# A change to a kernel

A Trainium2 kernel in Tile. Each change is traced through the code before it is run; then its result is given, and at the end why.

## The inputs

From the reference program:

~~~python
D_MODEL = 1024
BATCH = 1
SEQ = 256
DEPTH = 1
N_MIXERS = 2
D_RNN = 1280
LRU_BLOCKS = 16
LRU_BLOCK_W = D_RNN // LRU_BLOCKS
CONV_W = 4
LRU_C = 8.0
N_HEADS = 16
N_KV_HEADS = 4
HEAD_DIM = 64
GROUP = N_HEADS // N_KV_HEADS
WINDOW = 128
ATT_BLOCK = WINDOW
Q_DIM = N_HEADS * HEAD_DIM
KV_DIM = N_KV_HEADS * HEAD_DIM
QKV_DIM = Q_DIM + 2 * KV_DIM
N_GROUPS = 4
EXPERTS_PER_GROUP = 8
N_EXPERTS = N_GROUPS * EXPERTS_PER_GROUP
TOP_K = 2
D_EXPERT = 512
MOE_BLOCK = 128
ALPHA = (2 * DEPTH) ** 0.25
BETA = (8 * DEPTH) ** -0.25
LN_EPS = 1e-5
N_REC_LAYERS = (DEPTH + N_MIXERS - 1) // N_MIXERS
N_ATT_LAYERS = DEPTH // N_MIXERS
DEPTH_2 = 2
ALPHA_2 = (2 * DEPTH_2) ** 0.25
BETA_2 = (8 * DEPTH_2) ** -0.25
N_A = (DEPTH_2 + 1) // 2
N_B = DEPTH_2 // 2
D_FF = 2816
ML_HEADS = 4
ML_DQK = D_MODEL // (2 * ML_HEADS)
ML_DV = D_MODEL // ML_HEADS
ML_QK = ML_HEADS * ML_DQK
ML_PROJ = 2 * ML_QK + 2 * D_MODEL + 4 * ML_HEADS
CHUNK = 64
N_Q_HEADS = D_MODEL // HEAD_DIM
BLOCK = 128
def setup_inputs(seed=0):
    out = dict(first_inputs(seed))
    for name, value in second_inputs(seed + 1).items():
        if name != "x":
            out[name + "_2"] = value
    return out
def setup_inputs(seed=0):
    import zlib
    import numpy as np
    out = dict(_drawn_inputs(seed))
    spreads = {}
    factors = {'rec_conv_b': 2.821,
     'rec_b_r': 34.006,
     'rec_b_i': 26.102,
     'moe_b_group': 4.853,
     'moe_b_expert': 4.93,
     'ml_norm_g_2': 26.488,
     'at_sink_2': 31.648}
    for name, (base, spread) in spreads.items():
        noise = np.random.default_rng([zlib.crc32(name.encode()), seed]).standard_normal(out[name].shape)
        drawn = base * np.exp(spread * noise) if base else spread * noise
        out[name] = __import__('jax').numpy.asarray(drawn.astype(out[name].dtype))
    for name, factor in factors.items():
        out[name] = (out[name] * factor).astype(out[name].dtype)
    return out
~~~

## The kernel

This version passes the check below. Parts that the changes do not touch are left out, as marked.

~~~python
import math
from contextlib import ExitStack
import numpy as np
import concourse.bass as bass
import concourse.tile as tile
from concourse import mybir
F32 = mybir.dt.float32
F16 = mybir.dt.float16
I32 = mybir.dt.int32
AF = mybir.ActivationFunctionType
OP = mybir.AluOpType
AX = mybir.AxisListType.X
P = 128
S = 256
D = 1024
KD = D // P
NT = S // P
D_RNN = 1280
CT = D_RNN // P
BW = 80
N_EXP = 32
CAP = 32
D_EXP = 512
D_FF = 2816
NF = D_FF // P
H = 4
DV = 256
NQ = 16
HD = 64
EPS = 1e-5
ALPHA1 = 2.0 ** 0.25
ALPHA2 = 4.0 ** 0.25
WIN = 128
BIG = 1e30
SW = 256.0
SX = 16.0
SH = 4.0
SY = 4.0
CE = 2048
RAW = 2
GATE_PAIRS = [[kt for kt in range(CT)
# ... lines 42 to 44 left out
N_PAIRS = sum(len(x) for x in GATE_PAIRS)
GATE_M_PER_CHUNK = 5
GATE_COLS = max(sum(len(x) for x in GATE_PAIRS[m:m + GATE_M_PER_CHUNK])
                for m in range(0, CT, GATE_M_PER_CHUNK)) * P
class Stream:
# ... lines 50 to 52 left out
        self.live = {"s": [], "h": []}
# ... lines 54 to 62 left out
    def add(self, ap, cols, kind, pool="s"):
        self.chunks.append((ap, cols, kind, pool))
        return len(self.chunks) - 1
    def _slot(self, pool, c, dtype):
        live = self.live[pool]
        while live and live[0][1]:
            live.pop(0)
        if len(live) >= self.cap[pool]:
            return None
        live.append([c, False])
        if pool == "s":
            return self.spool.tile([P, CE], F32, tag="w", name=f"ws{c}")
        if dtype == F32:
            return self.hpool.tile([P, CE], F32, tag="wp", name=f"wm{c}")
        return self.hpool.tile([P, 2, CE], F16, tag="wp", name=f"wp{c}")
    def _free(self, pool, c):
        for e in self.live[pool]:
            if e[0] == c:
                e[1] = True
    def loads(self):
        while self.dma_at < len(self.chunks):
            c = self.dma_at
            ap, cols, kind, pool = self.chunks[c]
            if pool == "h" and any(x[2] != "raw" for x in self.chunks[self.prep_at:c]):
                return
            t = self.given.get(pool) if pool not in self.cap else self._slot(pool, c, F32)
            if t is None:
                return
            self.stage[c] = t
            if c == self.halves:
                self.nc.sync.dma_start(t[:, :cols // 2], ap[:, :cols // 2])
                self.nc.sync.dma_start(t[:, cols // 2:cols], ap[:, cols // 2:])
            else:
                self.nc.sync.dma_start(t[:, :cols], ap)
            self.dma_at += 1
    def give(self, name, ap):
        self.given[name] = ap
        self.loads()
# ... lines 101 to 126 left out
    def pump(self, n=1):
        self.loads()
        if not self.hold:
            for _ in range(n):
                if self.prep_at >= self.limit or not self.prep_one():
                    break
        self.loads()
    def get(self, c):
        while self.prep_at <= c:
            if not self.prep_one():
                raise RuntimeError(f"chunk {c} cannot be had")
        self.loads()
        if self.chunks[c][2] == "raw":
            return self.stage[c]
        return self.pair[c]
    def done(self, c):
        if self.chunks[c][2] == "raw":
            self.stage.pop(c, None)
            if self.chunks[c][3] in self.cap:
                self._free(self.chunks[c][3], c)
        else:
            self.pair.pop(c, None)
            self._free("h", c)
class Build:
    def __init__(self, tc, ins, out, ns=7, nh=7, stages=None):
        self.tc, self.nc, self.i, self.out = tc, tc.nc, ins, out
        self.ns, self.nh = ns, nh
        self.stages = stages
    def mm3(self, ps, w, x, first, last, swap=False):
        mm = self.nc.tensor.matmul
        wh, wl = w
        xh, xl = x
        a = ((wh, xh), (wl, xh), (wh, xl))
        for n, (l, r) in enumerate(a):
            mm(ps, l, r, start=first and n == 0, stop=last and n == 2)
    def run(self):
        with ExitStack() as ctx:
            tc, nc = self.tc, self.nc
            ctx.enter_context(tc.manual_schedule())
            self.cp = ctx.enter_context(tc.tile_pool(name="cp", bufs=1))
            self.act = ctx.enter_context(tc.tile_pool(name="act", bufs=1))
            sp = ctx.enter_context(tc.tile_pool(name="sp", bufs=self.ns))
            hp = ctx.enter_context(tc.tile_pool(name="hp", bufs=self.nh))
            self.pj = ctx.enter_context(tc.tile_pool(name="pj", bufs=4, space=bass.MemoryType.PSUM))
            self.po = ctx.enter_context(tc.tile_pool(name="po", bufs=1, space=bass.MemoryType.PSUM))
# ... lines 172 to 175 left out
    def bank(self, name):
        return self.pj.tile([P, 512], F32, tag="pj", name=name)
    def plan(self):
        st, i = self.st, self.i
        self.c = {}
        def seq(key, ap, kind):
            self.c[key] = [st.add(ap[n], ap.shape[-1], kind) for n in range(ap.shape[0])]
# ... lines 183 to 192 left out
        for q in range(N_EXP // 4):
            for m, h in (("w1", 0), ("w3", 0), ("w1", 1), ("w3", 1), ("w2", 0), ("w2", 1)):
                for e in range(4):
                    self.c["moe"][q, m, h, e] = st.add(i["moe_" + m][4 * q + e, h], CE, "raw",
                                                             first[n] if n < len(first) else
                                                             cyc[(n - len(first)) % len(cyc)])
                    n += 1
        st.halves = self.c["moe"][N_EXP // 4 - 1, "w2", 1, 3]
        self.moe_first, self.moe_last = self.c["moe"][0, "w1", 0, 0], len(st.chunks) - 1
        for f in range(4):
            if f == 0:
                self.c["ffn_in", f] = [st.add(i["ffn_in"][f][j], CE, "raw" if j < RAW else SW) for j in range(NF)]
            else:
                seq(("ffn_in", f), i["ffn_in"][f], SW)
            seq(("ffn_out", f), i["ffn_out"][f], SW)
# ... lines 208 to 213 left out
                seq("at_qkv", i["at_qkv"], SW)
                seq("at_out", i["at_out"], SW)
    def const_tile(self, shape, dtype, name):
        return self.cp.tile(shape, dtype, name=name)
    def consts(self):
        nc, i = self.nc, self.i
        self.st.loads()
        jp = self.const_tile([P, P], I32, "jp")
        nc.gpsimd.iota(jp, pattern=[[1, P]], base=0, channel_multiplier=-1)
        self.ident = self.const_tile([P, P], F32, "ident")
        nc.vector.tensor_scalar(self.ident, jp, 0.0, None, op0=OP.is_equal)
        self.jp = jp
        self.rp = self.const_tile([P, 9, CT], F32, "rp")
        nc.scalar.dma_start(self.rp, i["rec_par"])
        self.lnc = self.const_tile([P, 2, 8, KD], F32, "lnc")
        nc.scalar.dma_start(self.lnc, i["ln_col"])
        self.lns = self.const_tile([P, 2, 8, KD], F32, "lns")
        nc.vector.tensor_scalar(self.lns, self.lnc, SX, None, op0=OP.mult)
        self.mhalf = self.const_tile([P, 1], F32, "mhalf")
        nc.gpsimd.memset(self.mhalf, -0.5)
        self.gb = self.const_tile([64, 2], F32, "gb")
        nc.scalar.dma_start(self.gb, i["ml_gb"])
        self.sk = self.const_tile([P, NQ // 2, 4], F32, "sk")
        self.xa = self.act.tile([P, NT, D], F32, name="xa")
        nc.scalar.dma_start(self.xa, i["x_tok"])
        self.xhl = self.act.tile([P, CE], F32, name="xhl")
        xhl = self.xhl.bitcast(F16).rearrange("p (a k s) -> p a k s", a=2, k=KD)
        self.xh, self.xl = xhl[:, 0], xhl[:, 1]
        self.rr = self.act.tile([P, NT, D], F32, name="rr")
    def ln_rows(self, n):
        t = self.act.tile([P, 2, D], F32, tag="lnr", name=f"lnr{n}")
        self.nc.gpsimd.dma_start(t, self.i["ln_row"][n:n + 1].to_broadcast([P, 2, D]))
        self.lnr = t
    def rstd(self, out, var, eps):
        nc = self.nc
        nc.gpsimd.tensor_scalar_add(out, var, eps)
        nc.gpsimd.tensor_tensor(out, out, self.mhalf.to_broadcast(list(out.shape)), op=OP.pow)
    def ln_a(self, n, tt, src, rc):
        nc = self.nc
        r = self.rr[:, tt]
        mv = self.ln_stats(n, tt, r, [
            lambda h=h: nc.vector.scalar_tensor_tensor(r[:, h * 512:(h + 1) * 512], self.xa[:, tt, h * 512:(h + 1) * 512],
                                                       rc, src[h], op0=OP.mult, op1=OP.add) for h in range(2)])
        return r, mv
    def ln_stats(self, n, tt, r, make):
        nc = self.nc
        stt = self.act.tile([P, 2, 6], F32, tag="bst", bufs=2, name=f"bst{n}_{tt}")
        mv = self.act.tile([P, 3], F32, tag="mv", bufs=2, name=f"mv{n}_{tt}")
        for m in make:
            m()
        for h in range(2):
            nc.vector.bn_stats(stt[:, h], r[:, h * 512:(h + 1) * 512])
        nc.vector.bn_aggr(mv[:, 0:2], stt)
        return mv
    def ln_z(self, z, r, mv, eps):
        self.rstd(mv[:, 2:3], mv[:, 1:2], eps)
        for h in range(2):
            s = slice(h * 512, (h + 1) * 512)
            self.nc.vector.tensor_scalar(z[:, s], r[:, s], mv[:, 0:1], mv[:, 2:3], op0=OP.subtract, op1=OP.mult)
        return z
    def ln_t(self, n, tt, z, split=True, defer=False):
        nc = self.nc
        tab = self.lns if split else self.lnc
        xs = self.act.tile([P, KD, P], F32, tag="xs", bufs=2, name=f"xs{n}_{tt}")
        t0 = tt * P
        ps = [self.po.tile([P, 512], F32, tag=f"po{tt}{h}", name=f"lt{n}_{tt}{h}") for h in range(2)]
        def high(h):
            ks = slice(4 * h, 4 * h + 4)
            nc.scalar.activation(self.xh[:, ks, t0:t0 + P], xs[:, ks, :], AF.Copy)
        for h in range(2):
            for k in range(4):
                kk = 4 * h + k
                nc.tensor.transpose(ps[h][:, k * P:(k + 1) * P], z[:, kk * P:(kk + 1) * P], self.ident)
        for h in range(2):
            for k in range(4):
                kk = 4 * h + k
                src, g, b = ps[h][:, k * P:(k + 1) * P], tab[:, 0, n, kk:kk + 1], tab[:, 1, n, kk:kk + 1]
                if k == 3:
                    nc.scalar.activation(xs[:, kk, :], src, AF.Identity, scale=g, bias=b)
                else:
                    nc.vector.tensor_scalar(xs[:, kk, :], src, g, b, op0=OP.mult, op1=OP.add)
            if split and not defer:
                high(h)
        def lows():
            for h in range(2):
                ks = slice(4 * h, 4 * h + 4)
                nc.vector.tensor_tensor(self.xl[:, ks, t0:t0 + P], xs[:, ks, :], self.xh[:, ks, t0:t0 + P],
                                        op=OP.subtract)
        def both():
            high(0)
            high(1)
            lows()
        if defer:
            return xs, both
        if split:
            lows()
        return xs
    def ln_x(self, tt, z):
        nc = self.nc
        nc.gpsimd.tensor_tensor(self.xa[:, tt], z, self.lnr[:, 0], op=OP.mult)
        nc.gpsimd.tensor_tensor(self.xa[:, tt], self.xa[:, tt], self.lnr[:, 1], op=OP.add)
    def ln_final(self, tt, r, mv, eps):
        nc = self.nc
        self.rstd(mv[:, 2:3], mv[:, 1:2], eps)
        sl = [slice(h * 512, h * 512 + 512) for h in range(2)]
        for s in sl:
            nc.vector.scalar_tensor_tensor(r[:, s], r[:, s], mv[:, 0:1], self.lnr[:, 0, s], op0=OP.subtract, op1=OP.mult)
        for n, s in enumerate(sl):
            nc.vector.scalar_tensor_tensor(r[:, s], r[:, s], mv[:, 2:3], self.lnr[:, 1, s], op0=OP.mult, op1=OP.add)
            (nc.sync, nc.scalar)[n].dma_start(self.out[tt * P:(tt + 1) * P, s], r[:, s])
    def x3(self, k, ts=slice(0, S)):
        return self.xh[:, k, ts], self.xl[:, k, ts]
    def wpair(self, t, a, b):
        return t[:, 0, a:b], t[:, 1, a:b]
    def out_proj(self, n, key, yh, yl, nk, scale, alpha, fill, split=True, final=False, order=None, hooks={}):
        nc, st = self.nc, self.st
        ids = self.c[key]
        lead = min(6, nk - 1)
        po = [[self.po.tile([P, 512], F32, tag=f"po{t}{h}", name=f"po{n}_{t}{h}") for h in range(2)] for t in range(2)]
        used = {}
        def step(t, k):
            c = ids[k // 2]
            w = st.get(c)
            o = (k % 2) * D
            for h in range(2):
                self.mm3(po[t][h], (yh[:, k, t * P:(t + 1) * P], yl[:, k, t * P:(t + 1) * P]),
                         self.wpair(w, o + h * 512, o + h * 512 + 512), k == 0, k == nk - 1)
            used[c] = used.get(c, 0) + 1
            if used[c] == 4:
                st.done(c)
            if t == 0 or used[c] == 4:
                st.pump(2)
        rc, eps = alpha * scale, EPS * scale * scale
        if order is None:
            order = [(0, k) for k in range(lead)]
            for k in range(lead, nk):
                order += [(0, k), (1, k - lead)]
        for m, (t, k) in enumerate(order):
            if m in hooks:
                hooks[m]()
            if m == len(order) - 4:
                st.hold = True
            step(t, k)
        rest = [k for k in range(nk) if (1, k) not in order]
        r0, mv0 = self.ln_a(n, 0, po[0], rc)
        if final:
            self.ln_final(0, r0, mv0, eps)
            for k in rest:
                step(1, k)
            r1, mv1 = self.ln_a(n, 1, po[1], rc)
            self.ln_final(1, r1, mv1, eps)
            return
        z0 = self.ln_z(r0, r0, mv0, eps)
        for k in rest[:-2]:
            step(1, k)
        xs0 = self.ln_t(n, 0, z0, split)
        self.ln_x(0, z0)
        step(1, nk - 2)
        step(1, nk - 1)
        r1, mv1 = self.ln_a(n, 1, po[1], rc)
        z1 = self.ln_z(r1, r1, mv1, eps)
        fill(0, 0, xs0)
        st.hold = False
        st.pump(1)
        xs1 = self.ln_t(n, 1, z1, split)
        self.ln_x(1, z1)
        fill(0, 1, xs0)
        fill(1, 0, xs1)
        fill(1, 1, xs1)
    def rglru(self):
        nc, st, i = self.nc, self.st, self.i
        with ExitStack() as ctx:
            wk = ctx.enter_context(self.tc.tile_pool(name="rg", bufs=2))
            xc = wk.tile([P, CT, S], F32, bufs=1, name="xc")
            aa = wk.tile([P, CT, S], F32, bufs=1, name="aa")
            vv = wk.tile([P, CT, S], F32, bufs=1, name="vv")
            mm_ = wk.tile([P, CT, S], F32, bufs=1, name="mm_")
            self.ln_rows(0)
            self.router_consts()
            cw, cb, br, bi, lam = 0, 4, 5, 6, 7
            xw = st.get(self.c["x"][0]).rearrange("p (k s) -> p k s", k=KD)
            for h in range(2):
# ... lines 396 to 401 left out
            def proj(key, m, pump=True):
                c = self.c[key][m // 2]
                w = st.get(c)
                p = self.bank(f"pr{key}{m}")
                for k in range(KD):
                    a = ((m % 2) * KD + k) * P
                    self.mm3(p[:, :S], self.wpair(w, a, a + P), xp(k), k == 0, k == KD - 1)
                if m % 2:
                    st.done(c)
                    if pump:
                        st.pump(2)
                return p
            st.get(self.c["rec_in_r"][0])
            rp = self.rp
            g = wk.tile([P, 6, CT], F32, bufs=1, name="rgp")
# ... lines 417 to 424 left out
            xrp = [wk.tile([P, S + 4], F32, bufs=1, name=f"xrp{n}") for n in range(3)]
# ... lines 426 to 429 left out
            def gate(m):
                c = self.c["gates"][m // GATE_M_PER_CHUNK]
                w = st.get(c)
                n0 = sum(len(GATE_PAIRS[q]) for q in range(m - m % GATE_M_PER_CHUNK, m))
                p = self.bank(f"pg{m}")
                for gi in range(2):
                    cc = self.c["gates"][gi * 2 + m // GATE_M_PER_CHUNK]
# ... lines 437 to 444 left out
                tr = wk.tile([P, S], F32, name=f"tr{m}", tag="tr")
                ti = wk.tile([P, S], F32, name=f"ti{m}", tag="ti")
# ... lines 447 to 454 left out
            def conv(m, p):
                t = xrp[m % 3]
                nc.scalar.activation(t[:, 3:3 + S], p[:, :S], AF.Copy, scale=inv)
                x = xc[:, m]
                nc.vector.tensor_scalar(x, t[:, 0:S], rp[:, cw, m:m + 1], rp[:, cb, m:m + 1], op0=OP.mult, op1=OP.add)
                for k in range(1, 4):
                    nc.vector.scalar_tensor_tensor(x, t[:, k:k + S], rp[:, cw + k, m:m + 1], x, op0=OP.mult, op1=OP.add)
# ... lines 462 to 472 left out
            def gelu(m):
                gl[m] = wk.tile([P, S], F32, name=f"gl{m}", tag="tr")
                nc.scalar.activation(gl[m], ps.pop(m)[:, :S], AF.Gelu_apprx_tanh, scale=inv)
            yb = {}
            def mix(m):
                nc.vector.tensor_tensor(vv[:, m], vv[:, m], mm_[:, m], op=OP.mult)
                nc.vector.tensor_tensor_scan(vv[:, m], aa[:, m], vv[:, m], 0.0, op0=OP.mult, op1=OP.add)
                yb[m] = wk.tile([P, S], F32, name=f"yy{m}", tag="ti")
                nc.vector.scalar_tensor_tensor(yb[m], vv[:, m], 0.5 * SY, gl[m], op0=OP.mult, op1=OP.mult)
                nc.scalar.activation(yh[:, m], yb[m], AF.Copy)
            def low(m):
                nc.vector.tensor_tensor(yl[:, m], yb[m], yh[:, m], op=OP.subtract)
# ... lines 485 to 497 left out
            low(CT - 1)
            self.logits = self.bank("logits")
            self.xs = {}
            def fill(tt, part, xs):
                self.xs[tt] = xs
                if part == 1:
                    return
                for k in range(KD):
                    nc.tensor.matmul(self.logits[:, tt * 36:tt * 36 + 36], xs[:, k], self.wr[:, k], start=k == 0,
                                     stop=k == KD - 1)
            self.wr = self.act.tile([P, KD, 36], F32, name="wr")
            nc.scalar.dma_start(self.wr, i["moe_r"])
            self.out_proj(0, "rec_out", yh, yl, CT, SY * SW, ALPHA1, fill, split=False)
    def softplus(self, pool, z, shape, name):
        nc = self.nc
        t = [pool.tile(shape, F32, bufs=1, name=f"{name}{n}") for n in range(4)]
        self.log1pexp(t, z)
        nc.vector.scalar_tensor_tensor(t[3], z, 0.0, t[2], op0=OP.max, op1=OP.add)
        return t[3]
    def log1pexp(self, t, z):
        nc = self.nc
        V = nc.vector
# ... lines 520 to 529 left out
    def router_consts(self):
        nc = self.nc
        V = nc.vector
        T = lambda shape, name: self.cp.tile(shape, F32, name=name)
# ... lines 534 to 547 left out
    def router(self, wk):
        nc = self.nc
        T = lambda shape, name: wk.tile(shape, F32, bufs=1, name=name)
        V = nc.vector
        jf, jm, ones = self.jf, self.jm, self.ones
        L = T([P, NT, 36], "L")
        V.tensor_tensor(L, self.logits[:, :72].rearrange("p (t n) -> p t n", t=NT),
                        self.rb[:, None, :].to_broadcast([P, NT, 36]), op=OP.add)
        G = L[:, :, 0:4]
        def first_max(x, n, o, name):
            m, f, c = T([P, NT, 1], name + "m"), T([P, NT, 1], name + "f"), T([P, NT, n], name + "c")
            V.tensor_reduce(m, x, axis=AX, op=OP.max)
            for t in range(NT):
                V.scalar_tensor_tensor(c[:, t], x[:, t], m[:, t], jm[:, 0:n], op0=OP.is_equal, op1=OP.mult)
            V.tensor_reduce(f, c, axis=AX, op=OP.min)
            for t in range(NT):
                V.tensor_scalar(o[:, t], jm[:, 0:n], f[:, t], None, op0=OP.is_equal)
            return m
        go = T([P, NT, 4], "go")
        gm = first_max(G, 4, go, "g")
        M = T([P, 3, NT, 32], "M")
        X = T([P, NT, 32], "X")
# ... lines 570 to 576 left out
        V.tensor_tensor(M[:, 2], M[:, 0], M[:, 1], op=OP.add)
        p = self.bank("rank")
        nc.tensor.matmul(p[:, 0:32], self.tri, M[:, 2, 0], start=True, stop=True)
        nc.tensor.matmul(p[:, 32:64], ones, M[:, 2, 0], start=True, stop=False)
# ... lines 581 to 587 left out
        R = p[:, 0:64].rearrange("p (t e) -> p t e", t=NT)
# ... lines 589 to 593 left out
        slot = T([P, NT, 2], "slot")
# ... lines 595 to 599 left out
        def gates():
            gg = T([P, NT, 1], "gg")
            V.tensor_reduce(gg, ge, axis=AX, op=OP.add)
            V.reciprocal(gg, gg)
            V.tensor_scalar(gt[:, :, 0:1], gt[:, :, 1:2], 1.0, None, op0=OP.add)
            V.reciprocal(gt[:, :, 0:1], gt[:, :, 0:1])
            V.tensor_tensor(gt[:, :, 0:1], gt[:, :, 0:1], gg, op=OP.mult)
            V.tensor_tensor(gt[:, :, 1:2], gt[:, :, 1:2], gt[:, :, 0:1], op=OP.mult)
        def spill():
# ... lines 609 to 615 left out
            V.tensor_tensor(gov, gov, gov2, op=OP.add)
            pf = self.bank("flag")
            nc.tensor.matmul(pf[:, 0:1], ones, cnt, start=True, stop=True)
            flag = wk.tile([P, 1], I32, bufs=1, name="flag")
# ... lines 620 to 622 left out
    def moe(self, fill):
        nc, st, i = self.nc, self.st, self.i
        V = nc.vector
        with ExitStack() as ctx:
            wk = ctx.enter_context(self.tc.tile_pool(name="mo", bufs=2))
            flat = lambda t: t.rearrange("p a b -> p (a b)")
            acc = wk.tile([P, NT, D], F32, bufs=1, name="acc")
            yb = wk.tile([P, 2, D], F32, bufs=1, name="yb")
            hx = wk.tile([P, 4, D_EXP], F32, bufs=1, name="hx")
            slot, gt, gates, spill = self.router(wk)
            lnr = self.act.tile([P, 2, D], F32, tag="lnr", name="lnrw")
            for n, t in (("hx", flat(hx)), ("acc", flat(acc)), ("xhl", self.xhl), ("y", flat(yb)), ("r", flat(self.rr)),
                         ("lnr", flat(lnr))):
                st.give(n, t)
            nq = N_EXP // 4
            jq = self.jq
            sq = wk.tile([P, nq, NT, 2], F32, bufs=1, name="sq")
            for q in range(nq):
                V.tensor_scalar(sq[:, q], slot, float(-P * q), None, op0=OP.add)
            nc.scalar.dma_start(self.sk, i["at_sink"].to_broadcast([P, NQ // 2, 4]))
            def select(q):
                oh = wk.tile([P, NT, P], F32, name=f"oh{q}", tag="oh")
                og = wk.tile([P, NT, P], F32, name=f"og{q}", tag="og")
                t2 = wk.tile([P, NT, P], F32, name=f"ot{q}", tag="ot")
                for t in range(NT):
                    V.tensor_scalar(og[:, t], jq, sq[:, q, t, 0:1], None, op0=OP.is_equal)
                    V.tensor_scalar(t2[:, t], jq, sq[:, q, t, 1:2], None, op0=OP.is_equal)
                V.tensor_tensor(oh, og, t2, op=OP.add)
                xg = wk.tile([P, KD, P], F32, name=f"xg{q}", tag="xg")
                for h in range(2):
                    p = self.bank(f"xg{q}_{h}")
                    for k in range(4):
                        kk = 4 * h + k
                        for t in range(NT):
                            nc.tensor.matmul(p[:, k * P:(k + 1) * P], self.xa[:, t, kk * P:(kk + 1) * P], oh[:, t],
                                             start=t == 0, stop=t == NT - 1)
                    V.tensor_copy(xg[:, 4 * h:4 * h + 4], p.rearrange("p (k s) -> p k s", k=4))
                if q == 0:
                    gates()
                for t in range(NT):
                    V.tensor_scalar(og[:, t], og[:, t], gt[:, t, 0:1], None, op0=OP.mult)
                    V.scalar_tensor_tensor(og[:, t], t2[:, t], gt[:, t, 1:2], og[:, t], op0=OP.mult, op1=OP.add)
                p = self.bank(f"st{q}")
                for t in range(NT):
                    nc.tensor.transpose(p[:, t * P:(t + 1) * P], og[:, t], self.ident)
                sT = wk.tile([P, S], F32, name=f"sT{q}", tag="sT")
                nc.scalar.activation(sT, p[:, :S], AF.Copy)
                return xg, sT
            def quad_in(q, xg):
                hp = {}
                for m in ("w1", "w3"):
                    hp[m] = self.bank(f"h{m}{q}")
                for h in range(2):
                    for m in ("w1", "w3"):
                        ws = [st.get(self.c["moe"][q, m, h, e]) for e in range(4)]
                        for k in range(4):
                            for e in range(4):
                                r = slice(e * CAP, (e + 1) * CAP)
                                nc.tensor.matmul(hp[m][r, :], xg[:, 4 * h + k, r], ws[e][:, k * 512:(k + 1) * 512],
                                                 start=h == 0 and k == 0, stop=h == 1 and k == 3)
                        for e in range(4):
                            st.done(self.c["moe"][q, m, h, e])
                        st.loads()
                hd = hx[:, q % 2]
                nc.scalar.activation(hd, hp["w1"], AF.Silu)
                V.tensor_tensor(hd, hd, hp["w3"], op=OP.mult)
                return hd
            def quad_t(q, hd):
                p = self.bank(f"ht{q}")
                for k in range(4):
                    nc.tensor.transpose(p[:, k * P:(k + 1) * P], hd[:, k * P:(k + 1) * P], self.ident)
                hT = hx[:, 2 + q % 2].rearrange("p (k s) -> p k s", k=4)
                nc.scalar.activation(hT, p.rearrange("p (k s) -> p k s", k=4), AF.Copy)
                return hT
            def quad_out(q, hT, sT):
                yp = [self.po.tile([P, 512], F32, tag=f"po0{n}", name=f"yp{q}_{n}") for n in range(2)]
                for h in range(2):
                    ws = [st.get(self.c["moe"][q, "w2", h, e]) for e in range(4)]
                    if q == nq - 1 and h == 1:
                        steps = [[(e, k) for e in (0, 1)] for k in (0, 1)] + [[(2, 0)], [(2, 1), (3, 0)], [(3, 1)]]
                    else:
                        steps = [[(e, k) for e in range(4)] for k in range(2)]
                    for step in steps:
                        for n in range(2):
                            for e, k in step:
                                r = slice(e * CAP, (e + 1) * CAP)
                                nc.tensor.matmul(yp[n][r, :], hT[:, 2 * h + k, r],
                                                 ws[e][:, k * D + n * 512:k * D + n * 512 + 512],
                                                 start=h == 0 and k == 0, stop=h == 1 and k == 1)
                    for e in range(4):
                        st.done(self.c["moe"][q, "w2", h, e])
                    st.loads()
                y = yb[:, q % 2]
                for n in range(2):
                    nc.scalar.activation(y[:, n * 512:(n + 1) * 512], yp[n], AF.Copy)
                return y
            def combine_mm(q, y, sT, t, n):
                last = q == nq - 1
                c = self.po.tile([P, 512], F32, tag=f"po{1 - t if last else 1}{n}", name=f"cb{q}_{t}{n}")
                nc.tensor.matmul(c, sT[:, t * P:(t + 1) * P], y[:, n * 512:(n + 1) * 512], start=True, stop=True)
                return c
            def combine_add(c, t, n):
                s = slice(n * 512, (n + 1) * 512)
                V.tensor_tensor(acc[:, t, s], acc[:, t, s], c, op=OP.add)
            def combine(q, y, sT):
                for t in range(NT):
                    for n in range(2):
                        combine_add(combine_mm(q, y, sT, t, n), t, n)
            nxt = select(0)
            prev = None
            for q in range(nq):
                xg, sT = nxt
                hd = quad_in(q, xg)
                if q + 1 < nq:
                    nxt = select(q + 1)
                if prev:
                    combine(*prev)
                hT = quad_t(q, hd)
                if q == nq - 1:
                    st.limit = len(st.chunks)
                prev = (q, quad_out(q, hT, sT), sT)
                if q == 0:
                    V.tensor_scalar(acc, self.xa, ALPHA1, None, op0=OP.mult)
                    gov, flag = spill()
                    self.overflow(wk, acc, hx, yb, gov, flag)
                if q == 3:
                    self.ln_rows(1)
            st.hold = True
            c = {(t, n): combine_mm(*prev, t, n) for t in range(NT) for n in range(2)}
            stt = wk.tile([P, NT, 2, 6], F32, bufs=1, name="mst")
            mv = wk.tile([P, NT, 3], F32, bufs=1, name="mmv")
            def stat(t, n):
                combine_add(c[t, n], t, n)
                V.bn_stats(stt[:, t, n], acc[:, t, n * 512:(n + 1) * 512])
            def agg(t):
                V.bn_aggr(mv[:, t, 0:2], stt[:, t])
                self.rstd(mv[:, t, 2:3], mv[:, t, 1:2], EPS)
            def norm(t):
                for n in range(2):
                    s = slice(n * 512, (n + 1) * 512)
                    V.tensor_scalar(self.rr[:, t, s], acc[:, t, s], mv[:, t, 0:1], mv[:, t, 2:3], op0=OP.subtract,
                                    op1=OP.mult)
            stat(0, 0)
            stat(0, 1)
            agg(0)
            stat(1, 0)
            norm(0)
            stat(1, 1)
            agg(1)
            xs0, split0 = self.ln_t(1, 0, self.rr[:, 0], defer=True)
            norm(1)
            for part in range(RAW):
                fill(0, part, xs0)
            xs1, split1 = self.ln_t(1, 1, self.rr[:, 1], defer=True)
            for t in range(NT):
                self.ln_x(t, self.rr[:, t])
            split0()
            split1()
            for part in range(RAW):
                fill(1, part, xs1)
            st.hold = False
            st.pump(2)
    def overflow(self, wk, acc, hx, yb, gov, flag):
        nc, i = self.nc, self.i
        V = nc.vector
        n = nc.values_load(flag[0:1, 0:1], min_val=0, max_val=2 * S)
        with self.tc.If(n > 0):
            hT = yb[:, 1].rearrange("p (k s) -> p k s", k=4)
            sg = hx[:, 0, 0:S]
            g2 = wk.tile([P, NT, N_EXP], F32, bufs=1, name="ovg")
            wb = [hx[:, 1], hx[:, 3]]
            with self.tc.For_i(0, N_EXP, 1) as e:
                flat = {m: i["moe_" + m][bass.ds(e, 1)].rearrange("a h p c -> p (a h) c") for m in ("w1", "w3", "w2")}
                for f in range(4):
                    ps = self.bank(f"ovp{f}")
                    for n_, m in enumerate(("w1", "w3")):
                        for h in range(2):
                            src = flat[m][:, h, :].rearrange("p (k c) -> p k c", k=4)[:, :, f * P:(f + 1) * P]
                            nc.sync.dma_start(wb[h].rearrange("p (k c) -> p k c", k=4), src)
                        for t in range(NT):
                            for k in range(KD):
                                nc.tensor.matmul(ps[:, n_ * S + t * P:n_ * S + (t + 1) * P],
                                                 wb[k // 4][:, (k % 4) * P:(k % 4 + 1) * P], self.xs[t][:, k],
                                                 start=k == 0, stop=k == KD - 1)
                    nc.scalar.activation(sg, ps[:, :S], AF.Silu)
                    V.tensor_tensor(hT[:, f], sg, ps[:, S:], op=OP.mult)
                for nn in range(2):
                    ps = [self.bank(f"ovo{nn}{t}") for t in range(NT)]
                    for f in range(4):
                        nc.sync.dma_start(wb[f % 2], flat["w2"][:, f // 2, (f % 2) * D + nn * 512:(f % 2) * D + nn * 512 + 512])
                        for t in range(NT):
                            nc.tensor.matmul(ps[t], hT[:, f, t * P:(t + 1) * P], wb[f % 2], start=f == 0, stop=f == 3)
                    for t in range(NT):
                        s = slice(nn * 512, nn * 512 + 512)
                        V.scalar_tensor_tensor(acc[:, t, s], ps[t], gov[:, t, 0:1], acc[:, t, s], op0=OP.mult, op1=OP.add)
                V.tensor_copy(g2[:, :, 0:N_EXP - 1], gov[:, :, 1:N_EXP])
                V.tensor_copy(gov[:, :, 0:N_EXP - 1], g2[:, :, 0:N_EXP - 1])
    def ffn_fill(self, f):
        st = self.st
        self.__dict__.setdefault("jb", {})
        def fill(tt, part, xs):
            for j in range(2 * part, 2 * part + 2):
                w = st.get(self.c["ffn_in", f][j])
                if tt == 0:
                    self.jb[f, j] = self.bank(f"j{f}_{j}")
                for a in range(2):
                    self.ffn_mm(self.jb[f, j], w, a, slice(tt * P, (tt + 1) * P))
                if tt == 1:
                    st.done(self.c["ffn_in", f][j])
                    if j < 3:
                        st.pump(1)
        return fill
    def raw_fill(self, f):
        st = self.st
        self.__dict__.setdefault("jb", {})
        def fill(tt, j, xs):
            c = self.c["ffn_in", f][j]
            w = st.get(c)
            if tt == 0:
                self.jb[f, j] = self.bank(f"j{f}_{j}")
            for a in range(2):
                o = a * S + tt * P
                for k in range(KD):
                    b = (k * 2 + a) * P
                    self.nc.tensor.matmul(self.jb[f, j][:, o:o + P], w[:, b:b + P], xs[:, k], start=k == 0,
                                          stop=k == KD - 1)
            if tt == 1:
                st.done(c)
        return fill
    def ffn_mm(self, p, w, a, ts):
        for k in range(KD):
            o = (k * 2 + a) * P
            self.mm3(p[:, a * S + ts.start:a * S + ts.stop], self.wpair(w, o, o + P), self.x3(k, ts), k == 0,
                     k == KD - 1)
    def ffn(self, f, n, nfill, final=False):
        nc, st = self.nc, self.st
        with ExitStack() as ctx:
            wk = ctx.enter_context(self.tc.tile_pool(name=f"ff{f}", bufs=3))
            self.ln_rows(n)
            hh = wk.tile([P, NF, S], F16, bufs=1, name=f"hh{f}")
            hl = wk.tile([P, NF, S], F16, bufs=1, name=f"hl{f}")
            hv = {}
            def evac(j, p):
                inv = 1.0 / (SX if f == 0 and j < RAW else SX * SW)
                sg = wk.tile([P, S], F32, name=f"sg{f}_{j}", tag="sg")
                nc.scalar.activation(sg, p[:, :S], AF.Silu, scale=inv)
                hv[j] = wk.tile([P, S], F32, name=f"hv{f}_{j}", tag="hv")
                nc.vector.scalar_tensor_tensor(hv[j], p[:, S:], SH * inv, sg, op0=OP.mult, op1=OP.mult)
                if j:
                    split(j - 1)
            def split(j):
                nc.scalar.activation(hh[:, j], hv[j], AF.Copy)
                nc.vector.tensor_tensor(hl[:, j], hv[j], hh[:, j], op=OP.subtract)
            for j in range(NF):
# ... lines 877 to 880 left out
                w = st.get(c)
                p = self.bank(f"j{f}_{j}")
                for a in range(2):
                    self.ffn_mm(p, w, a, slice(0, S))
# ... lines 885 to 889 left out
    def ml_fill(self):
        st = self.st
        self.mb = {}
        def fill(tt, part, xs):
            ts = slice(tt * P, (tt + 1) * P)
            if tt == 0:
                for n in (0, 1) if part == 0 else (2, 3):
                    self.mb[n] = self.bank(f"mb{n}")
            if part == 0:
                c = self.c["ml_g"][0]
                w = st.get(c)
                for a in range(2):
                    for k in range(KD):
                        o = (k * 2 + a) * 64
                        self.mm3(self.mb[0][0:64, a * S + tt * P:a * S + (tt + 1) * P], self.wpair(w, o, o + 64),
                                 self.x3(k, ts), k == 0, k == KD - 1)
                if tt == 1:
                    st.done(c)
                    self.ml_gates()
            for m in (0, 1) if part == 0 else (2, 3, 4, 5):
                self.qk_mm(self.mb[1 + m // 2], m, ts, "ml_qk", tt == 1)
        return fill
    def ml_gates(self):
        V = self.nc.vector
        inv = 1.0 / (SX * SW)
        self.gz = self.act.tile([64, S], F32, name="gz")
        self.gi = self.act.tile([64, S], F32, name="gi")
        V.tensor_scalar(self.gz, self.mb[0][0:64, 0:S], inv, self.gb[:, 0:1], op0=OP.mult, op1=OP.add)
        V.tensor_scalar(self.gi, self.mb[0][0:64, S:2 * S], inv, self.gb[:, 1:2], op0=OP.mult, op1=OP.add)
        self.st.pump(1)
        self.st.hold = True
    def qk_mm(self, p, m, ts, key, last):
        st = self.st
        c = self.c[key][m // 2]
        w = st.get(c)
        b = (m % 2) * S
        for k in range(KD):
            o = ((m % 2) * KD + k) * P
            self.mm3(p[:, b + ts.start:b + ts.stop], self.wpair(w, o, o + P), self.x3(k, ts), k == 0, k == KD - 1)
        if last and m % 2:
            st.done(c)
            st.pump(1)
    def mlstm(self, n, nfill):
        nc, st, i = self.nc, self.st, self.i
        V = nc.vector
        inv = 1.0 / (SX * SW)
        with ExitStack() as ctx:
            wk = ctx.enter_context(self.tc.tile_pool(name="ml", bufs=2))
            self.ln_rows(n)
            one = lambda shape, name, dtype=F32: wk.tile(shape, dtype, bufs=1, name=name)
# ... lines 940 to 955 left out
            def scan(out, a, b, op0, op1):
                V.tensor_tensor_scan(out[0:32], a[0:32], b[0:32], 0.0, op0=op0, op1=op1)
                V.tensor_tensor_scan(out[32:64, ::-1], a[32:64, ::-1], b[32:64, ::-1], 0.0, op0=op0, op1=op1)
# ... lines 959 to 970 left out
            st.pump(1)
            pk = self.bank("mk6")
            for m in (6, 7):
                self.qk_mm(pk, m, slice(0, S), "ml_qk", True)
            evac(kT[:, 2:4], pk, ks)
            def tok_proj(h, j):
                c = self.c["ml_vo"][2 * h + j]
                w = st.get(c)
                p = self.bank(f"vo{h}{j}")
                for t in range(NT):
                    for k in range(KD):
                        self.mm3(p[:, t * DV:(t + 1) * DV], self.x3(k, slice(t * P, (t + 1) * P)),
                                 self.wpair(w, k * DV, (k + 1) * DV), k == 0, k == KD - 1)
                st.done(c)
                st.pump(2)
                return p
# ... lines 987 to 989 left out
            def emit_v(h):
                p = tok_proj(h, 0)
                vE[h] = wk.tile([P, NT, DV + 1], F32, name=f"vE{h}", tag="vE")
                nc.gpsimd.memset(vE[h][:, :, DV:DV + 1], 1.0)
                nc.scalar.activation(vE[h][:, :, 0:DV], p.rearrange("p (t d) -> p t d", t=NT), AF.Copy, scale=inv)
            def emit_w(h):
                pm = self.bank(f"pm{h}")
                for d in range(2):
                    r = 32 * d + h
                    nc.tensor.matmul(pm[:, d * S:(d + 1) * S], self.ident[0:64, r:r + 1].to_broadcast([64, P]), mm,
                                     start=True, stop=True)
                ps = self.bank(f"ps{h}")
                for s in range(NT):
                    nc.tensor.matmul(ps[:, s * S:(s + 1) * S], kT[:, h, s * P:(s + 1) * P], qT[:, h], start=True,
                                     stop=True)
                w = wk.tile([P, 2, 3, P], F32, name=f"W{h}", tag="W")
                W[h] = w
                for d in range(2):
                    r = 32 * d + h
                    b = d * S
                    full = (0, 1) if d == 0 else (1, 0)
                    for t in range(NT):
                        V.scalar_tensor_tensor(w[:, d, t], pm[:, b + t * P:b + (t + 1) * P], bc(t, r), hiF[:, d],
# ... lines 1013 to 1016 left out
                for d in range(2):
                    for t in range(NT):
                        V.tensor_tensor(w[:, d, t], w[:, d, t], ps[:, t * S + t * P:t * S + t * P + P], op=OP.mult)
                    s, tt = (0, 1) if d == 0 else (1, 0)
                    V.tensor_tensor(w[:, d, 2], w[:, d, 2], ps[:, s * S + tt * P:s * S + tt * P + P], op=OP.mult)
            def emit_o(h):
                p = tok_proj(h, 1)
                o = wk.tile([P, NT, DV], F32, name=f"og{h}", tag="og")
                nc.scalar.activation(o, p.rearrange("p (t d) -> p t d", t=NT), AF.Tanh, scale=0.5 * inv)
                for t in range(NT):
                    V.scalar_tensor_tensor(o[:, t], o[:, t], 1.0, ng[:, h * DV:(h + 1) * DV], op0=OP.add, op1=OP.mult)
                og[h] = o
            def emit_pv(h, alt=False):
                w, v = W[h], vE[h]
                pv = {}
                for t in range(NT):
                    for d in range(2):
                        if alt:
                            p = self.bank(f"pv{h}{t}{d}")
                        else:
                            p = self.po.tile([P, 512], F32, tag=f"po{t}{d}", name=f"pv{h}{t}{d}")
                        both = (t == 1 and d == 0) or (t == 0 and d == 1)
                        nc.tensor.matmul(p[:, 0:DV + 1], w[:, d, t], v[:, t], start=True, stop=not both)
                        if both:
# ... lines 1041 to 1043 left out
            def emit_h(h, pv):
                hn = wk.tile([P, NT, DV], F32, name=f"hn{h}", tag="hn")
                st6 = wk.tile([P, NT, 6], F32, name=f"ms{h}", tag="ms")
                mv = wk.tile([P, NT, 2], F32, name=f"mv{h}", tag="mvh")
                rs = wk.tile([P, NT], F32, name=f"rs{h}", tag="rsh")
                dn = wk.tile([P, NT, 2], F32, name=f"dn{h}", tag="dn")
# ... lines 1050 to 1067 left out
            def emit_y(h, hn):
                p = self.bank(f"my{h}")
                for k in range(2):
                    for t in range(NT):
                        nc.tensor.transpose(p[:, k * S + t * P:k * S + (t + 1) * P], hn[:, t, k * P:(k + 1) * P],
                                            self.ident)
                pr = p.rearrange("p (k s) -> p k s", k=2)
                s = slice(2 * h, 2 * h + 2)
                nc.scalar.activation(yh[:, s], pr, AF.Copy, scale=0.5 * SY)
                V.scalar_tensor_tensor(yl[:, s], pr, 0.5 * SY, yh[:, s], op0=OP.mult, op1=OP.subtract)
            emit_v(0)
            pc = self.bank("pcols")
            for n_, src in ((0, bb), (2, gg)):
                for t in range(NT):
# ... lines 1082 to 1101 left out
    def at_fill(self):
        self.ab = {}
        def fill(tt, part, xs):
            ts = slice(tt * P, (tt + 1) * P)
            for m in range(4 * part, 4 * part + 4):
                if tt == 0 and m % 2 == 0:
                    self.ab[m // 2] = self.bank(f"ab{m}")
                self.qk_mm(self.ab[m // 2], m, ts, "at_qkv", tt == 1)
        return fill
    def attention(self, n, nfill):
        nc, st, i = self.nc, self.st, self.i
        V = nc.vector
        inv = 1.0 / (SX * SW)
        NPR = NQ // 2
        with ExitStack() as ctx:
            wk = ctx.enter_context(self.tc.tile_pool(name="at", bufs=2))
            self.ln_rows(n)
            one = lambda shape, name, dtype=F32: wk.tile(shape, dtype, bufs=1, name=name)
# ... lines 1120 to 1126 left out
            nv = wk.tile([P, 2, 3 * P], F32, tag="abt", name="nv")[:, 0]
# ... lines 1128 to 1132 left out
            def evac_qk(dst, p, scale):
                nc.scalar.activation(dst, p.rearrange("p (h s) -> p h s", h=2), AF.Copy, scale=scale)
# ... lines 1135 to 1138 left out
            def q_proj(m2):
                p = self.bank(f"aq{m2}")
                for m in range(2 * m2 + 2, 2 * m2 + 4):
                    self.qk_mm(p, m, slice(0, S), "at_qkv", True)
                evac_qk(qT[:, 2 * m2:2 * m2 + 2], p, qs)
            def v_proj():
                c = self.c["at_qkv"][5]
                w = st.get(c)
                p = self.bank("av")
                for t in range(NT):
                    for k in range(KD):
                        self.mm3(p[:, t * S:(t + 1) * S], self.x3(k, slice(t * P, (t + 1) * P)),
                                 self.wpair(w, k * S, (k + 1) * S), k == 0, k == KD - 1)
                st.done(c)
                st.pump(2)
                nc.scalar.activation(vv, p.rearrange("p (t d) -> p t d", t=NT), AF.Copy, scale=inv)
            def heads(pr):
                kt, x = divmod(pr, 4)
                return 8 * kt + x, 8 * kt + 4 + x
            E_, R_, PT = {}, {}, {}
            def score(pr):
                kt = pr // 4
                if pr % 2:
                    e = self.act.tile([P, D], F32, tag="xs", bufs=2, name=f"ae{pr}")
                else:
                    e = self.rr[:, pr // 2 % 2]
                e = e.rearrange("p (t a s) -> p t a s", t=NT, a=2)
                sm = wk.tile([P, 6, 4], F32, name=f"asm{pr}", tag="asm", bufs=4)
                bt = wk.tile([P, 2, 3 * P], F32, name=f"abt{pr}", tag="abt")
# ... lines 1168 to 1170 left out
                for a in range(2):
                    ps[a] = self.po.tile([P, 512], F32, tag=f"po{pr % 2}{a}", name=f"asc{pr}{a}")
# ... lines 1173 to 1192 left out
            DG = {}
            def diag(pr):
                sm = R_.pop(pr)
                V.tensor_tensor(sm[:, 4], sm[:, 4], sm[:, 3], op=OP.add)
                V.reciprocal(sm[:, 5], sm[:, 4])
                dg = wk.tile([P, 4, P], F32, name=f"adg{pr}", tag="adg")
                for c in range(4):
                    V.tensor_scalar(dg[:, c], self.ident, sm[:, 5, c:c + 1], None, op0=OP.mult)
                DG[pr] = dg
            def turn(pr):
                e, dg = E_.pop(pr), DG.pop(pr)
                for a in range(2):
                    p = self.bank(f"apt{pr}{a}")
                    for s in range(NT):
                        for t in range(NT):
                            nc.tensor.matmul(p[:, s * S + t * P:s * S + (t + 1) * P], e[:, t, a, s * P:(s + 1) * P],
                                             dg[:, 2 * t + a], start=True, stop=True)
                    x = wk.tile([P, NT, S], F32, name=f"apT{pr}{a}", tag="apT", bufs=4)
                    nc.scalar.activation(x, p.rearrange("p (s t) -> p s t", s=NT), AF.Copy)
                    PT[pr, a] = x
            AO = {}
            def av(pr):
                kt = pr // 4
                p = self.bank(f"ao{pr}")
                for a in range(2):
                    g = 2 * kt + a
                    for s in range(NT):
                        nc.tensor.matmul(p[a * HD:(a + 1) * HD, :S], vv[:, s, g * HD:(g + 1) * HD], PT[pr, a][:, s],
                                         start=s == 0, stop=s == NT - 1)
                nc.scalar.activation(oh[:, pr], p[:, :S], AF.Copy, scale=SY)
                AO[pr] = p
            def low(pr):
                V.scalar_tensor_tensor(ol[:, pr], AO.pop(pr)[:, :S], SY, oh[:, pr], op0=OP.mult, op1=OP.subtract)
# ... lines 1226 to 1242 left out
            def tail(n_):
# ... lines 1244 to 1249 left out
                elif n_ == 1:
                    turn(NPR - 1)
                    av(NPR - 2)
                    low(NPR - 2)
                else:
                    av(NPR - 1)
                    low(NPR - 1)
            self.out_proj(n, "at_out", oh, ol, KD, SY * SW, ALPHA2, nfill,
                          hooks={0: lambda: tail(0), 2: lambda: tail(1), 5: lambda: tail(2)})
    def body(self):
        self.rglru()
        self.moe(self.raw_fill(0))
        self.ffn(0, 2, self.ml_fill())
        self.mlstm(3, self.ffn_fill(1))
        self.ffn(1, 4, self.ffn_fill(2))
        self.ffn(2, 5, self.at_fill())
        self.attention(6, self.ffn_fill(3))
        self.ffn(3, 7, None, final=True)
def tiles(w, cols=P):
    k, m = w.shape
    return w.reshape(k // P, P, m // cols, cols).transpose(2, 1, 0, 3)
def pack2(t):
    n, p, k, c = t.shape
    return t.reshape(n // 2, 2, p, k, c).transpose(0, 2, 1, 3, 4).reshape(n // 2, p, 2 * k * c)
def rows2(w):
    k, m = w.shape
    return w.reshape(k // (2 * P), 2, P, m).transpose(0, 2, 1, 3).reshape(k // (2 * P), P, 2 * m)
def cols_of(v):
    return v.reshape(-1, P).T
# ... lines 1279 to 1349 left out
def kernel(**inputs):
    import concourse.bacc as bacc
    from concourse.bass_utils import run_bass_kernel_spmd
    arrays = layout(**inputs)
    nc = bacc.Bacc("TRN2", target_bir_lowering=False, num_devices=1)
    ins = {n: nc.dram_tensor("in_" + n, a.shape, mybir.dt.from_np(a.dtype), kind="ExternalInput").ap()
           for n, a in arrays.items()}
    out = nc.dram_tensor("out_0_dram", (S, D), F32, kind="ExternalOutput").ap()
    with tile.TileContext(nc) as tc:
        Build(tc, ins, out).run()
    r = run_bass_kernel_spmd(nc, [{"in_" + n: a for n, a in arrays.items()}], core_ids=[0])
    return r.results[0]["out_0_dram"].reshape(1, S, D)
~~~

## The check

Each version is built for the chip and then run in the instruction-level simulator with its race detector on. The run must end, and the outputs must be finite and agree with the reference within bounds. A version can fail by a data race, a semaphore race, a deadlock, NaN or inf, wrong values, a read of memory that it has not written, or a refusal by the build. The simulator fills memory that was never written with NaN and refuses most reads of bytes that still belong to an earlier tile. Tile gives a tile its slot at its first write; tiles of one tag take their slots in the order in which the code first writes them, while other ready work may be reordered; a deadlock over slots is found when the kernel is built. The race detector takes semaphore waits and drains, with what follows from them, as order. Queue order serves between TensorE's matmuls and transposes, except in the row-tile case below; on another engine it does not order a compute instruction's write after an earlier compute instruction's read, whatever the distance. It also counts as data races, when nothing orders them, two engines on one PSUM bank and 32-partition quadrant, reads included; two matmuls from different row tiles of one tiling mode into one bank and quadrant; and two Pool instructions in which different Q7 cores both read or both write the same 16 partitions, the cores being counted from each operand's start partition. A wait on an engine's compute instruction covers its earlier compute instructions. Most reads of SBUF or PSUM bytes last written under another tensor's name are refused, padding included.

## Change 1, to the kernel above

~~~diff
--- before.py
+++ after.py
@@ -288,7 +288,7 @@
             for k in range(4):
                 kk = 4 * h + k
                 src, g, b = ps[h][:, k * P:(k + 1) * P], tab[:, 0, n, kk:kk + 1], tab[:, 1, n, kk:kk + 1]
-                if k == 3:
+                if k == 3 or defer and k == 1:
                     nc.scalar.activation(xs[:, kk, :], src, AF.Identity, scale=g, bias=b)
                 else:
                     nc.vector.tensor_scalar(xs[:, kk, :], src, g, b, op0=OP.mult, op1=OP.add)
@@ -767,13 +767,14 @@
             agg(0)
             stat(1, 0)
             norm(0)
+            xs0, split0 = self.ln_t(1, 0, self.rr[:, 0], defer=True)
             stat(1, 1)
             agg(1)
-            xs0, split0 = self.ln_t(1, 0, self.rr[:, 0], defer=True)
             norm(1)
-            for part in range(RAW):
+            fill(0, 0, xs0)
+            xs1, split1 = self.ln_t(1, 1, self.rr[:, 1], defer=True)
+            for part in range(1, RAW):
                 fill(0, part, xs0)
-            xs1, split1 = self.ln_t(1, 1, self.rr[:, 1], defer=True)
             for t in range(NT):
                 self.ln_x(t, self.rr[:, t])
             split0()
~~~

### Trace

1. The hunks in order.
 - Hunk 1, `if k == 3 or defer and k == 1:`, moves chunk k=1 of each half in deferred `ln_t` calls from VectorE `tensor_scalar` to ScalarE `activation(... AF.Identity, scale=g, bias=b)`. It reads a PSUM bank under `po{tt}{h}` and writes `xs`.
 - Hunk 2a moves `ln_t(1, 0, ...)` ahead of `stat(1, 1)` and `agg(1)`. It touches tags `po00`, `po01`, tag `xs` and `self.rr[:, 0]`.
 - Hunk 2b splits the fill loop: `fill(0, 0, xs0)`, then `ln_t(1, 1, ...)` (`po10`, `po11`), then `fill(0, 1, xs0)`. It touches `pj` banks, two raw weight chunks and `xs`.

2. Hunk 1: is the new operand legal? Precedence gives `k == 3 or (defer and k == 1)`. The source is a [128,128] F32 slice of PSUM; scale and bias are [P,1] SBUF columns of `lns`, since `split` keeps its default True. ScalarE computes func(scale*in + bias), the same affine form as `op0=OP.mult, op1=OP.add`. The k=3 line already has this shape. Chunks 1, 3, 5, 7 go to ScalarE and 0, 2, 4, 6 to VectorE, so all eight are written. Values agree.

3. Hunk 1: can VectorE and ScalarE now meet in one bank? Both read `ps[h]`, and the Trainium skill's PSUM page counts read against read in one bank and quadrant as a collision. Tile tracks banks within a tensor and serializes two engines there, so k=0 (VectorE), k=1 (ScalarE), k=2, k=3 alternate under waits. Slower, but ordered.

4. Hunk 2a: who holds `po00` and `po01` when `ln_t(1, 0)` writes them? The pool is `tile_pool(name="po", bufs=1, ...)`, one slot per tag. With `last` true, `tag=f"po{1 - t if last else 1}{n}"` gives:
 - c[0,0] in `po10`, c[0,1] in `po11`;
 - c[1,0] in `po00`, c[1,1] in `po01`.
 All four are written by the comprehension before any `stat`. `ln_t(1, 0)` takes `f"po{tt}{h}"` with tt=0: ps[0] in `po00`, ps[1] in `po01`.

5. When are these slots given back? The last reader of c[t,n] is `combine_add(c[t, n], t, n)` inside `stat(t, n)`, on VectorE.
 - Before: stat(0,0), stat(0,1), agg(0), stat(1,0), norm(0), stat(1,1), agg(1), then `ln_t(1, 0)`. Both slots are free by then.
 - After: stat(0,0), stat(0,1), agg(0), stat(1,0), norm(0), `ln_t(1, 0)`, stat(1,1).
 So `po00` is released by stat(1,0) in time, while `po01` still belongs to c[1,1], whose reader comes later in the code.

6. Does that close into a cycle? TensorE: transposes kk=0..3 go into ps[0] and proceed. Transpose kk=4 is the first write of ps[1] and needs `po01`, so it waits for the release of c[1,1], which depends on `combine_add(c[1, 1], 1, 1)`. VectorE in code order: norm(0); xs chunks 0 and 2 from ps[0]; xs chunks 4 and 6 from ps[1]; then `stat(1, 1)`. Chunk 4 needs transpose kk=4. Thus kk=4 waits for stat(1,1), stat(1,1) stands behind chunk 4 on VectorE, and chunk 4 waits for kk=4.

7. Could reordering break it? `stat(1, 1)` needs only `acc` and c[1,1], so it is ready work that a free scheduler could lift above chunk 4. However, `run` enters `ctx.enter_context(tc.manual_schedule())`, whose name says that the written order is kept on each engine. VectorE is a strict FIFO by the Trainium skill's TensorE page, so nothing passes chunk 4 once queued. The exact reach of `manual_schedule` is not printed; that is the residual doubt. If the order is kept, the cycle is certain and independent of data.

8. Could it instead show as overwritten data? The release depends on all accessors of c[1,1], the later one included, so the transpose waits rather than overwriting. The fault is therefore waiting, not a race or a stale read.

9. Hunk 2b: `ln_t(1, 1)` takes `po10` and `po11`, last read by stat(0,0) and stat(0,1), which precede it. `xs` has `bufs=2`: xs0 and xs1 coexist. `fill(0, 0)` and `fill(0, 1)` take two of the four `pj` banks, and `jb[0, 1]` is still taken before the `fill(1, part)` calls use it. TensorE merely gets the transposes of z1 between the two fills; `norm(1)` has been written before them. These places close.

10. `split0()` and `split1()` still come after both `ln_t` calls and the raw fills; their reads of `xs` and writes to `self.xh`, `self.xl` are unchanged. Nothing is found there.

11. Ranking: the only fault is the one-slot tag `po01`, asked for by ps[1] in `ln_t(1, 0)` before the reader of c[1,1] is issued. The forecast is a slot deadlock, expected when the kernel is built, with the possibility that scheduling freedom lifts `stat(1, 1)` and lets it pass.

Verdict before the run: it deadlocks (chance of passing: 14 in 100).

### Result

The version deadlocked.

~~~text
DeadlockException: Deadlock detected!
Tile lt1_01_3260 (needed by I-3265, InstMatmult from kernel.py::286) is waiting for a slot of tag 'po01' of pool 'po' (bufs=1); all of that tag's slots are held by cb7_11_3243.
Tile ws219_3365 (needed by I-3366, InstDMACopy from kernel.py::96) is waiting for a slot of tag 'w' of pool 'sp' (bufs=7); all of that tag's slots are held by ws212_3151, ws213_3153, ws214_3171, ws215_3227, ws216_3229, ws217_3231, ws218_3233.
If the tiles on a line above must be live at the same time, raise bufs= for their tag or give some of them another tag.
  line 1359, in kernel: with tile.TileContext(nc) as tc:
~~~

## Trying a fix

Steps 4 to 6 found this fault: `lt1_01`, `ps[1]` of the early `ln_t`, waits at I-3265 for `po01`, held by `cb7_11`, which is `c[1, 1]`. The `ws219` line likely follows from the same stall. Here `stat(1, 1)` is to be written before `ln_t`; `agg(1)` can stay behind it.

~~~diff
--- before.py
+++ after.py
@@ -768,6 +768,6 @@
             stat(1, 0)
             norm(0)
+            stat(1, 1)
             xs0, split0 = self.ln_t(1, 0, self.rr[:, 0], defer=True)
-            stat(1, 1)
             agg(1)
             norm(1)
~~~

With `stat(1, 1)` written first, the last reader of `cb7_11` precedes the first write of `lt1_01`, so `po01` comes free. `agg(1)` still follows the transposes, and the split fill stays. No tile or byte is added, and the order of the stream's calls is that of the passing kernel, so `ws219` should find its slot. The remaining risk is a second fault around the interleaved fills or the ScalarE chunks. Chance of passing: 93 in 100.

The patched version passed the check.

The pass confirms that reading `c[1, 1]` before `ln_t(1, 0)` frees `po01`; the `ws219` wait is gone too. The patch cures the fault without added tiles. It gives up writing the transposes of tile 0 ahead of `stat(1, 1)`; they remain ahead of `agg(1)`. The new ScalarE chunks and the interleaved fills passed together, so neither is proven alone, and the patched version was not run on a chip.

## Why change 1 failed

A tile waits for its tag's one slot until the holder's last reader is done; if that reader stands behind work that needs the waiting tile, neither can proceed. The message names the waiting tile and the holder, and `bufs=1` of the pool `po` gives the tag one slot; that the holder's last reader stands behind the wait is read from the code.

In the earlier kernel `stat(1, 0)` and `stat(1, 1)` both stood before `ln_t(1, 0)`, so the last readers of `c[1, 0]` and `c[1, 1]` were written before the transposes asked for `po00` and `po01`.

On a chip. The build stops while the instructions are being ordered, so no program exists and nothing reaches a chip.

The trace in hindsight. Steps 4 to 6 decided it and hold. Step 10 is false where it says that the splits come "after both `ln_t` calls and the raw fills": `fill(0, ...)` precedes them, while `fill(1, part, xs1)` follows; the conclusion is unaffected. Step 7's doubt, that a scheduler might lift `stat(1, 1)` above chunk 4, is settled for this build: the deadlock shows that it did not. The trace did not foresee the `sp` line, which went away with the first wait in the patched version. It named no second fault, and the pass showed none.

To carry over. When a call that takes tiles is moved, list the present holders of every tag it takes. Where all slots of a tag are held, check that a slot can come free: a holder's last use must not wait for, or stand in a kept order behind, work that needs the new tile. Writing that last use before the call, as here, is one way.
